# A change to a kernel

A Trainium2 kernel in raw Bass. Each change is traced through the code before it is run; then its result is given, and at the end why.

## The inputs

From the reference program:

~~~python
D_MODEL = 1024
BATCH = 1
SEQ = 256
DEPTH = 1
DEC_BATCH = 8
DEC_SEQ = 8
PAST_LEN = 2048
PAGE_SIZE = 128
RET_HEADS = 4
RET_DK = 128
RET_DV = 256
RET_QK = RET_HEADS * RET_DK
RET_V = RET_HEADS * RET_DV
ROPE_BASE = 10000.0
SSM_INNER = 2 * D_MODEL
SSM_HEADDIM = 64
SSM_HEADS = SSM_INNER // SSM_HEADDIM
SSM_GROUPS = 4
SSM_DSTATE = 128
CONV_WIDTH = 4
CONV_DIM = SSM_INNER + 2 * SSM_GROUPS * SSM_DSTATE
DT_MIN = 0.001
DT_MAX = 0.1
CHUNK = 128
N_EXPERTS = 32
TOP_K = 4
D_FF = D_MODEL
SWIGLU_LIMIT = 7.0
SWIGLU_ALPHA = 1.702
MOE_BLOCK = 128
EPS = 1e-6
IN_PROJ_DIM = 2 * RET_QK + 2 * RET_V + SSM_INNER + CONV_DIM + SSM_HEADS + 2 * D_MODEL
kernel_name = 'retnet_mamba2_gptoss_hybrid_step'
~~~

The reference program's inputs, by name, type and shape:

~~~text
x_prompt: float32 [1, 256, 1024]
x_sample: float32 [8, 8, 1024]
state_ret: float32 [1, 8, 4, 128, 256]
state_ssm: float32 [1, 8, 32, 64, 128]
state_conv: float32 [1, 8, 3, 3072]
norm_mix: float32 [1, 1024]
w_in: float32 [1, 1024, 10272]
ret_norm: float32 [1, 4, 256]
w_out_ret: float32 [1, 1024, 1024]
conv_w: float32 [1, 4, 3072]
conv_b: float32 [1, 3072]
dt_bias: float32 [1, 32]
a_log: float32 [1, 32]
d_skip: float32 [1, 32]
ssm_norm: float32 [1, 2048]
w_out_ssm: float32 [1, 2048, 1024]
w_out: float32 [1, 1024, 1024]
norm_ffn: float32 [1, 1024]
w_router: float32 [1, 1024, 32]
b_router: float32 [1, 32]
w_gate_up: float32 [1, 32, 1024, 2048]
b_gate_up: float32 [1, 32, 2048]
w_down: float32 [1, 32, 1024, 1024]
b_down: float32 [1, 32, 1024]
norm_final: float32 [1024]
~~~

## The kernel

This version passes the check below. Parts that the changes do not touch are left out, as marked.

~~~python
from contextlib import ExitStack, contextmanager
import math
import numpy as np
import concourse.bass as bass
from concourse import mybir
F32 = mybir.dt.float32
BF16 = mybir.dt.bfloat16
I32 = mybir.dt.int32
U32 = mybir.dt.uint32
ALU = mybir.AluOpType
ACT = mybir.ActivationFunctionType
AX = mybir.AxisListType
P = 128
D_MODEL = 1024
SEQ, DEC_BATCH, DEC_SEQ, PAST_LEN = 256, 8, 8, 2048
TOKENS = SEQ + DEC_BATCH * DEC_SEQ
TILES = 3
ROWS = (128, 128, 64)
TOK0 = (0, 128, 256)
SAMPLE = slice(SEQ, TOKENS)
NS = DEC_BATCH * DEC_SEQ
RET_HEADS, RET_DK, RET_DV = 4, 128, 256
SSM_HEADS, HEADDIM, GROUPS, DSTATE = 32, 64, 4, 128
HPG = SSM_HEADS // GROUPS
GW = HPG * HEADDIM
INNER = SSM_HEADS * HEADDIM
# ... lines 27 to 32 left out
CH = 512
# ... lines 34 to 37 left out
LANES = 64
PAIRS = DEC_BATCH // 2
HS = PAIRS * DEC_SEQ
# ... lines 41 to 44 left out
SLOTS = 9
# ... lines 46 to 53 left out
def constants():
# ... lines 55 to 57 left out
    same = js // DEC_SEQ == is_ // DEC_SEQ
# ... lines 59 to 61 left out
    def rows(a):
# ... lines 63 to 71 left out
    parts = {
# ... lines 73 to 76 left out
        "upto_s": rows((js <= is_) & same),
        "ones_s": rows(same),
        "mask": np.where(i >= j, 0.0, NEG),
        "mask_s": rows(np.where((is_ >= js) & same, 0.0, NEG)),
        "decay": np.concatenate([np.where(i >= j, np.exp(lg[h] * np.maximum(i - j, 0)), 0.0) * scale
                                 for h in range(RET_HEADS)], 1),
        "decay_s": rows(np.concatenate([np.where((is_ >= js) & same, np.exp(lg[h] * np.maximum(is_ - js, 0)), 0.0)
# ... lines 84 to 91 left out
        "k_decay_s": rows(np.exp(lg[None] * (DEC_SEQ - 1.0 - loc[:, None])) * scale),
        "pair_rows": rows(np.arange(NS)[:, None] // DEC_SEQ % PAIRS == np.arange(PAIRS)[None]),
        "seq_rows": rows(np.arange(NS)[:, None] // DEC_SEQ == np.arange(DEC_BATCH)[None]),
# ... lines 95 to 106 left out
    at, n = {}, 0
    for name, a in parts.items():
        at[name] = n
# ... lines 110 to 112 left out
class Chain:
    def __init__(self, eng, sem):
        self.eng, self.sem, self.n, self.at = eng, sem, 0, 0
    def link(self, ins):
        ins.then_inc(self.sem, 1)
        self.n += 1
        self.eng.wait_ge(self.sem, self.at + self.n)
    @contextmanager
    def fori(self, count, links):
        with self.eng.Fori(0, count) as i:
            first = self.n
            self.at = i * links
            yield i
            assert self.n - first == links, (self.n - first, links)
# ... lines 127 to 131 left out
def program(nc, x_all, cst, parc, rowp, norm_final, w_in, w_out_ret, w_out_ssm, w_out, w_router,
# ... lines 133 to 135 left out
    with ExitStack() as ctx:
# ... lines 137 to 147 left out
        TEMPS = sb("TEMPS", [P, 4608])
        SMALL = sb("SMALL", [P, 1472])
        def const(name, width, r=P, start=0):
            return CST[0:r, C[name] + start:C[name] + start + width]
# ... lines 152 to 174 left out
        QKV = region(18432, 6144).rearrange("p (t n) -> p t n", t=TILES)
        XS = region(24576, 6144).rearrange("p (t n) -> p t n", t=TILES)
        BTOK = region(30720, 1536).rearrange("p (t n) -> p t n", t=TILES)
        QKT = region(32256, 2560).rearrange("p (h n) -> p h n", h=2 * RET_HEADS)
        QTD = region(34816, 768).rearrange("p (h n) -> p h n", h=RET_HEADS)
        O = region(35584, 3072).rearrange("p (t n) -> p t n", t=TILES)
# ... lines 181 to 185 left out
                  region(14848, 1024)]
        CROSS = region(20480, 2048)[0:NS, :]
        SSM_PR = region(35584, 2048)
        XDT = region(10752, 2048)
        XEND = region(12800, 2048)
        RET_PR = region(14848, 1024)
        Z = region(10752, 6144).rearrange("p (t n) -> p t n", t=TILES)
        YT = region(10752, 5120).rearrange("p (k n) -> p k n", k=16)
        OT = region(15872, 2560).rearrange("p (k n) -> p k n", k=8)
        SG = region(18432, 5120).rearrange("p (m n) -> p m n", m=16)
        MERGED = region(32768, 2560).rearrange("p (k n) -> p k n", k=KT)
        ROT = TEMPS[:, 0:2048].rearrange("p (a n) -> p a n", a=4)
# ... lines 198 to 205 stand in the diff
        SM = TEMPS[:, 4096:4608].rearrange("p (h n) -> p h n", h=RET_HEADS)
        SIL = [TEMPS[:, 2048 + 512 * s:2560 + 512 * s] for s in range(2)]
        SIL_SAMPLE = [region(34304, 512), TEMPS[:, 4096:4608]]
        SQ_HEAD = TEMPS[:, 3072:3328]
        SQ = TEMPS[:, 0:1024]
        o = 0
        def small(n):
            nonlocal o
            o += n
            assert o <= 1472
            return SMALL[:, o - n:o]
        RMS = small(32)
        DTW = small(96 * 6).rearrange("p (a n) -> p a n", a=6)
        DT, DTA, CUM, ECUM, TOEND, LNW = (DTW[:, n, :].rearrange("p (t h) -> p t h", t=TILES) for n in range(6))
# ... lines 220 to 224 left out
        DT_PARTS = TEMPS[:, 3072:3392]
        SUMS_LEFT = TEMPS[:, 3072:3392]
        CONV_TAIL = small(24 * 3).rearrange("p (m i) -> p m i", i=3)
        CONV_TAIL_S = PARC[:, 160:160 + 576].rearrange("p (m b i) -> p m b i", b=DEC_BATCH, i=TAPS - 1)
        PS = [ctx.enter_context(nc.psum_tensor(f"PS{n}", [P, 512], F32)) for n in range(8)]
# ... lines 230 to 234 left out
        dve_order, pool_order = sem("dve_order"), sem("pool_order")
# ... lines 236 to 251 left out
        masks_ready, cross_mm, upd_mm, upd_evac = (
            sem("masks_ready"), sem("cross_mm"), sem("upd_mm"), sem("upd_evac"))
# ... lines 254 to 260 left out
        UPTO16 = TEMPS[:, 2848:2976].bitcast(BF16)
        LOG = TEMPS[:, 2976:3072].rearrange("p (t n) -> p t n", n=N_EXPERTS)
# ... lines 263 to 268 left out
        STEPS = (4, 5, 2, 3, 0, 1)
# ... lines 270 to 278 left out
        def heads(ap, n, width):
            return ap.unsqueeze(2).to_broadcast([ap.shape[0], n, width])
# ... lines 281 to 290 left out
        def w_cols(w, start, width=CH):
            return w[:, start:start + width].rearrange("(k p) n -> p k n", p=P)
        def w_ds(w, at, width=CH):
            return w[:, bass.ds(at, width)].rearrange("(k p) n -> p k n", p=P)
        def sync_mixer(sp):
# ... lines 296 to 299 left out
            sp.dma_start(ROWP[:, :, :].rearrange("p a b -> p (a b)"), rowp.to_broadcast([P, 128])).then_inc(s_par, 16)
            sp.dma_start(W[0], w_cols(w_in, COL_XBC)).then_inc(s_w[0], 16)
            sp.dma_start(W[1], w_cols(w_in, COL_XBC + CH)).then_inc(s_w[1], 16)
# ... lines 303 to 305 left out
            def stream(col, rounds, used, per_chunk, before):
                for s in range(2 if before is not None else 0):
                    sp.wait_ge(*before[s])
                    sp.dma_start(W[s], w_cols(w_in, col + CH * s)).then_inc(s_w[s], 16)
                if rounds > 1:
                    with sp.Fori(0, rounds - 1) as j:
                        for s in range(2):
                            sp.wait_ge(used, j * (2 * per_chunk) + per_chunk * (s + 1))
                            sp.dma_start(W[s], w_ds(w_in, j * (2 * CH) + (col + CH * (s + 2)))).then_inc(s_w[s], 16)
# ... lines 315 to 321 left out
            def states_out(p):
                sp.wait_ge(upd_evac, 12 * (p + 1))
# ... lines 324 to 331 left out
            for s in range(2):
                sp.wait_ge(qkv_mm, 9 + 3 * s)
                sp.dma_start(W[s], w_cols(w_in, COL_Z + CH * s)).then_inc(s_w[s], 16)
            for i, (c, t) in enumerate(Z_TILES):
                r = ROWS[t]
                sp.wait_ge(z_staged, i + 1)
                sp.dma_start(z_dram[TOK0[t]:TOK0[t] + r, CH * c:CH * (c + 1)],
                             Z_STAGE[i % 2][0:r, :]).then_inc(s_z_out[i % 2], 16)
                if i == 2:
                    sp.dma_start(W[0], w_cols(w_in, COL_Z + CH * 2)).then_inc(s_w[0], 16)
                if i == 5:
                    sp.dma_start(W[1], w_cols(w_in, COL_Z + CH * 3)).then_inc(s_w[1], 16)
                if i == 9:
                    sp.dma_start(W[0], w_cols(w_in, COL_G)).then_inc(s_w[0], 16)
                if i == 11:
                    sp.dma_start(W[1], w_cols(w_in, COL_G + CH)).then_inc(s_w[1], 16)
# ... lines 348 to 378 left out
            sp.dma_start(W[1], w_cols(w_in, COL_GATES + CH)).then_inc(s_w[1], 16)
            states_out(3)
            sp.wait_ge(upd_mm, 48)
# ... lines 382 to 393 left out
            for s in range(2):
                sp.wait_ge(gate_mm, 4 + 4 * s)
                sp.dma_start(W[s], w_cols(w_in, COL_GATES + CH * (s + 2))).then_inc(s_w[s], 16)
            for s in range(2):
                sp.wait_ge(gate_mm, 12 + 4 * s)
                sp.dma_start(W[s], w_cols(w_out_ret, CH * s)).then_inc(s_w[s], 16)
# ... lines 400 to 406 left out
            for s in range(2):
                sp.wait_ge(ob_mm, 6 + 2 * s)
                sp.dma_start(W[s], w_cols(w_out, CH * s)).then_inc(s_w[s], 16)
        def tensor_mixer(pe):
# ... lines 411 to 451 left out
            for k in range(KT):
                part = slice(SSM_HEADS * (k % 4), SSM_HEADS * (k % 4 + 1))
                mm = pe.matmul(PS[3][part, 0:TOKENS], WDT[:, k, :], HT[:, k, :], start=(k < 4), stop=(k >= 4),
                               tile_position=(0, SSM_HEADS * (k % 4)))
# ... lines 456 to 477 left out
            def turned_sums():
                pe.wait_ge(turn_evac, turns_to("x", 11))
                for t in range(TILES):
                    r = ROWS[t]
                    for n in range(3):
                        mm = pe.matmul(PS[7][SSM_HEADS * n:SSM_HEADS * (n + 1), TOK0[t]:TOK0[t] + r], DTA[0:r, t, :],
                                       const("upto_s" if t == 2 else "upto", r, r), start=True, stop=True,
                                       tile_position=(0, SSM_HEADS * n))
                mm.then_inc(cum_mm, 1)
            turned = {}
            for place, (kind, i) in enumerate(BESIDE_QKV):
# ... lines 489 to 515 left out
                if kind == "qk":
# ... lines 517 to 519 left out
                    for h in range(RET_HEADS):
                        mm = pe.transpose(quads(bank)[:, h, 0:r],
                                          QKV[0:r, t, 512 * half + P * h:512 * half + P * (h + 1)],
# ... lines 523 to 531 left out
            def front(u):
                t, g = UNITS[u]
                r = ROWS[t]
                tok = slice(TOK0[t], TOK0[t] + r)
# ... lines 536 to 538 left out
                pe.matmul(PS[4][0:r, P * (u % 2):P * (u % 2) + r], XBC[:, 16 + g, tok], XBC[:, 20 + g, tok],
                          start=True, stop=True)
                for h in range(HPG):
                    mm = pe.matmul(quads(PS[h // 4])[0:r, h % 4, 0:r],
                                   ONE_HEAD[0:96, HPG * g + h:HPG * g + h + 1].to_broadcast([96, r]),
                                   SUMS_T[0:96, tok], start=True, stop=True)
                    if h % 4 == 3:
                        mm.then_inc(seg_mm, 1)
            def back(u):
                t, g = UNITS[u]
                r = ROWS[t]
                cols = slice(GW * g, GW * (g + 1))
# ... lines 551 to 554 left out
                for h in range(HPG):
                    at = GW * g + HEADDIM * h
                    mm = pe.matmul(PS[5][0:r, HEADDIM * h:HEADDIM * (h + 1)], SEG[0:r, u % 2, h, 0:r],
                                   XDT[0:r, at:at + HEADDIM], start=True, stop=True)
                if t == 1:
                    pe.matmul(PS[6][0:r, :], XBC[:, 20 + g, P:2 * P], SSM_PR[:, cols], start=True, stop=True)
                if t < 2:
                    mm = pe.matmul(PS[7][:, :], BTOK[0:r, t, P * g:P * (g + 1)], XEND[0:r, cols],
# ... lines 563 to 583 left out
            def scores(t, bank):
                r = ROWS[t]
                tok = slice(TOK0[t], TOK0[t] + r)
                for h in range(RET_HEADS):
                    mm = pe.matmul(quads(bank)[0:r, h, 0:r], QKT[:, RET_HEADS + h, tok], QKT[:, h, tok],
                                   start=True, stop=True)
                mm.then_inc(score_mm, 1)
            def retain(t, banks):
                r = ROWS[t]
                pe.wait_ge(score_ready, t + 1)
                for h in range(RET_HEADS):
                    mm = pe.matmul(banks[h // 2][0:r, RET_DV * (h % 2):RET_DV * (h % 2 + 1)], SM[0:r, h, 0:r],
                                   QKV[0:r, t, 1024 + RET_DV * h:1024 + RET_DV * (h + 1)], start=(h % 2 == 0),
                                   stop=(t == 0), skip_group_check=True)
                return mm
            def retain_carried(banks):
                pe.wait_ge(qtd_ready, 1)
                pe.wait_ge(ret_evac, 2)
                for h in range(RET_HEADS):
                    mm = pe.matmul(banks[h // 2][:, RET_DV * (h % 2):RET_DV * (h % 2 + 1)], QTD[:, h, 0:P],
                                   RET_PR[:, RET_DV * h:RET_DV * (h + 1)], start=False, stop=True,
                                   skip_group_check=True)
                return mm
            def retain_sample():
                pe.wait_ge(score_ready, 3)
                for half in range(2):
                    for h in range(RET_HEADS):
                        mm = pe.matmul(CROSS_RET[HS * h:HS * (h + 1), RET_DV * half:RET_DV * (half + 1)],
                                       SM[0:NS, h, HS * half:HS * (half + 1)],
                                       QKV[0:NS, 2, 1024 + RET_DV * h:1024 + RET_DV * (h + 1)],
                                       start=(half == 0), stop=False, tile_position=(0, HS * h),
                                       skip_group_check=True)
                mm.then_inc(ret_mm, 1)
            def keep(t):
                pe.wait_ge(kdec_ready, t + 1)
                for h in range(RET_HEADS):
                    mm = pe.matmul(PS[3 + h // 2][:, RET_DV * (h % 2):RET_DV * (h % 2 + 1)],
                                   KDEC[:, P * h:P * (h + 1)],
                                   QKV[:, t, 1024 + RET_DV * h:1024 + RET_DV * (h + 1)], start=True, stop=True)
# ... lines 623 to 633 left out
            def g_unit(i, part=None):
                s, t = G_UNITS[i]
                if part != 1:
                    pe.wait_ge(s_w[s], 16 * 8)
                    if i >= 1:
                        pe.wait_ge(sil_ready, i)
                ks = range(KT) if part is None else range(4 * part, 4 * part + 4)
                mm = by_token(G_OUT, t, W[s], HT, ks)
                if part != 0:
                    mm.then_inc(g_mm, 1)
            def cross(p):
                pe.wait_ge(masks_ready, 2 * p + 1)
                for half in range(2):
                    at = (2 * p + half) % 5
                    pe.wait_ge(*moved_in(2 * p + half))
                    tok = slice(HS * half, HS * (half + 1))
                    for g in range(GROUPS):
                        pe.matmul(CROSS_SSM[half][HS * g:HS * (g + 1), :], CTM[p % 2][:, g, tok],
                                  SSM_IN[at][:, GW * g:GW * (g + 1)], start=(p == 0), stop=(p == PAIRS - 1),
                                  tile_position=(0, HS * g), skip_group_check=True)
                    for h in range(RET_HEADS):
                        mm = pe.matmul(CROSS_RET[HS * h:HS * (h + 1), RET_DV * half:RET_DV * (half + 1)],
                                       QTM[p % 2][:, h, tok], RET_IN[at][:, RET_DV * h:RET_DV * (h + 1)],
# ... lines 657 to 683 stand in the diff
            pe.wait_ge(ret_evac, 4)
# ... lines 685 to 694 stand in the diff
                if n >= 4:
                    pe.wait_ge(turn2_evac, n - 3)
                if kind == "y":
                    pe.wait_ge(y_scaled, t + 1)
                src = XS if kind == "y" else O
                for m in range(4):
                    mm = pe.transpose(quads(TURN_BANKS[n % 4])[:, m, 0:r],
                                      src[0:r, t, P * (4 * q + m):P * (4 * q + m + 1)], const("ident", r, r))
                mm.then_inc(turn2_mm, 1)
            for i in range(16):
                s, m = i // 4 % 2, i % 4
                if m == 0:
# ... lines 707 to 711 left out
                elif i == 4:
                    pe.wait_ge(upd_evac, 48)
# ... lines 714 to 749 left out
            def turn_half(t, half, bank):
                r = ROWS[t]
                pe.wait_ge(x1_ready, 3 * half + t + 1)
                for k in range(4):
                    at = CH * half + P * k
# ... lines 755 to 771 left out
        def token_parts(bank, t):
            if ROWS[t] == P:
                return [(slice(0, CH), bank[:, :])]
            return [(slice(CH // 2 * h, CH // 2 * (h + 1)), bank[NS * h:NS * (h + 1), 0:CH // 2]) for h in range(2)]
        def scalar_mixer(act):
            summed = 0
            def square_sum(src, r, col, sink):
# ... lines 779 to 782 left out
                act.activation(sink, src, ACT.Square, accum_out=RMS[0:r, col:col + 1]).then_inc(squares, 1)
# ... lines 784 to 792 left out
            with act.Fori(0, 3) as j:
                for s in range(2):
                    for m in range(4):
# ... lines 796 to 799 left out
                        act.activation(raw[:, TAPS - 1:PROMPT_RAW], PS[4 * s + m][:, 0:SEQ], ACT.Copy)
                        act.activation(
                            raw[:, PROMPT_RAW + 1:RAW].rearrange("p (b i) -> p b i", b=DEC_BATCH)[:, :, TAPS - 1:],
                            PS[4 * s + m][:, SAMPLE].rearrange("p (b i) -> p b i", b=DEC_BATCH),
                            ACT.Copy).then_inc(raw_ready, 1)
# ... lines 805 to 809 left out
            for place, (kind, i) in enumerate(BESIDE_QKV):
                if kind in ("x", "b", "qk"):
                    act.wait_ge(turn_mm, turns_to(kind, i))
                    bank = turn_bank(kind)
                    if kind == "x":
                        t, q = i // 4, i % 4
                        dst, src = XS[0:ROWS[t], t, CH * q:CH * (q + 1)], bank[0:ROWS[t], :]
                    elif kind == "b":
                        dst, src = BTOK[0:ROWS[i], i, :], bank[0:ROWS[i], :]
                    else:
                        t, half = i // 2, i % 2
                        dst = QKT[:, 4 * half:4 * half + 4, TOK0[t]:TOK0[t] + ROWS[t]]
                        src = quads(bank)[:, :, 0:ROWS[t]]
                    act.activation(dst, src, ACT.Copy).then_inc(turn_evac, 1)
                if place % 2 == 1:
                    tile = place // 2
                    c, t = tile // 3, tile % 3
# ... lines 827 to 832 stand in the diff
                    act.activation(ECUM, TOEND, ACT.Exp).then_inc(dt_logs, 1)
                    act.wait_ge(dt_arg, 2)
                    act.activation(LNW, CUM, ACT.Ln).then_inc(dt_logs, 1)
                if place == 11:
                    act.wait_ge(cum_read, 1)
                    for lo, hi, r in ((0, 2, P), (2, 3, NS)):
                        act.activation(ECUM[0:r, lo:hi, :], CUM[0:r, lo:hi, :], ACT.Exp)
                        act.activation(TOEND[0:r, lo:hi, :], TOEND[0:r, lo:hi, :], ACT.Exp)
                    act.activation(DEC_P, DEC_P, ACT.Exp)
                    act.activation(DEC_S, DEC_S, ACT.Exp).then_inc(cum_exp, 1)
            def decays(u):
                r = ROWS[UNITS[u][0]]
                for half in range(2):
# ... lines 846 to 849 left out
            for u in range(len(UNITS)):
# ... lines 851 to 856 left out
                for cols, src in token_parts(PS[2 + u % 2], t):
                    ins = act.activation(Z_STAGE[u % 2][0:ROWS[t], cols], src, ACT.Copy)
                ins.then_inc(z_staged, 1)
            for t in range(2):
                act.wait_ge(ret_evac, 2 * t + 1)
                for h in range(RET_HEADS):
                    square_sum(O[:, t, RET_DV * h:RET_DV * (h + 1)], P, 4 + 4 * t + h, SQ_HEAD)
# ... lines 864 to 867 left out
            def silu_of(i):
# ... lines 869 to 874 left out
                for cols, src in token_parts(G_OUT, t):
                    dst = SIL[whole % 2] if t < 2 else SIL_SAMPLE[s]
                    ins = act.activation(dst[0:r, cols], src, ACT.Silu)
# ... lines 878 to 882 left out
            for half in range(2):
                for g in range(GROUPS):
                    ins = act.activation(CROSS[HS * half:HS * (half + 1), GW * g:GW * (g + 1)],
                                         CROSS_SSM[half][HS * g:HS * (g + 1), :], ACT.Copy)
            ins.then_inc(sample_y, 1)
            silu_of(4)
            for half in range(2):
                for h in range(RET_HEADS):
                    ins = act.activation(O[HS * half:HS * (half + 1), 2, RET_DV * h:RET_DV * (h + 1)],
                                         CROSS_RET[HS * h:HS * (h + 1), RET_DV * half:RET_DV * (half + 1)], ACT.Copy)
# ... lines 893 to 895 left out
            for h in range(RET_HEADS):
                square_sum(O[0:NS, 2, RET_DV * h:RET_DV * (h + 1)], NS, 12 + h, SQ_HEAD[0:NS, :])
# ... lines 898 to 909 left out
            for t in range(TILES):
                r = ROWS[t]
                act.wait_ge(z_used, t + 1)
                for g in range(GROUPS):
                    square_sum(XS[0:r, t, GW * g:GW * (g + 1)], r, 16 + 4 * t + g, SQ[0:r, 0:GW])
# ... lines 915 to 919 left out
        def rms_of(dve, chain, lo, hi, width, nth, n_squares):
# ... lines 921 to 923 left out
            dve.wait_ge(deviation, nth)
            chain.link(dve.reciprocal(v, v))
        def vector_mixer(dve, chain):
# ... lines 927 to 931 left out
            for n in range(6):
# ... lines 933 to 935 left out
                dve.tensor_tensor(HT[:, k0:k0 + 4, TOK0[t]:TOK0[t] + r], quads(PS[n])[:, :, 0:r],
                                  heads(norm_mix[:, k0:k0 + 4], 4, r), ALU.mult).then_inc(ht_ready, 1)
# ... lines 938 to 945 left out
            for k in range(0, KT, 2):
                dve.tensor_tensor(HT[:, k:k + 2, :], HT[:, k:k + 2, :],
                                  PS[7][:, 0:TOKENS].unsqueeze(1).to_broadcast([P, 2, TOKENS]),
# ... lines 949 to 977 left out
            dve.scalar_tensor_tensor(TOEND, DT, -1.0, DT, ALU.mult, ALU.min).then_inc(dt_arg, 1)
# ... lines 979 to 981 left out
            chain.link(dve.tensor_scalar(TOEND, CUM, -1.0, None, ALU.add))
            chain.link(dve.tensor_tensor(TOEND, ECUM, TOEND, ALU.subtract))
            chain.link(dve.reciprocal(ECUM, CUM))
            chain.link(dve.tensor_tensor(TOEND, TOEND, ECUM, ALU.mult))
            dve.wait_ge(dt_logs, 3)
            chain.link(dve.tensor_tensor(LNW, LNW, TOEND, ALU.add))
            chain.link(dve.scalar_tensor_tensor(DT, DT, 0.0, LNW, ALU.max, ALU.add))
            dve.scalar_tensor_tensor(DTA, DT, -1.0, NA.unsqueeze(1).to_broadcast([P, TILES, 32]),
                                     ALU.mult, ALU.mult).then_inc(dta_ready, 1)
            def rotate(t):
                r = ROWS[t]
                dve.wait_ge(qkv_evac, 3 + t + 1)
                qk = QKV[0:r, t, 0:1024].rearrange("p (h e n) -> p h e n", h=8, e=2)
                lo, hi = qk[:, :, 0, :], qk[:, :, 1, :]
                cos, sin = (const(n, 64, r, 64 * t).unsqueeze(1).to_broadcast([r, 8, 64]) for n in ("cos", "sin"))
# ... lines 997 to 1010 left out
            for lo, hi, r in ((0, 2, P), (2, 3, NS)):
                dve.tensor_tensor(TOEND[0:r, lo:hi, :],
# ... lines 1013 to 1051 left out
            def weigh(u):
# ... lines 1053 to 1057 left out
                dve.tensor_tensor(v, v, cb.unsqueeze(1).to_broadcast([r, HPG, r]), ALU.mult).then_inc(wts_ready, 1)
            def spread(ap):
                return heads(ap, HPG, HEADDIM)
            def by_head(ap):
                return ap.rearrange("p (h n) -> p h n", h=HPG)
            def take(u):
                t, g = UNITS[u]
                r = ROWS[t]
                cols = slice(GW * g, GW * (g + 1))
                dve.wait_ge(back_mm, u + 1)
                if t == 2:
                    dve.tensor_tensor(XS[0:r, t, cols], XS[0:r, t, cols], PS[5][0:r, :], ALU.add).then_inc(y_evac, 1)
                    return
                chain.link(dve.tensor_tensor(XS[0:r, t, cols], XS[0:r, t, cols], PS[5][0:r, :], ALU.add))
                if t == 1:
                    dve.tensor_tensor(by_head(TMP[0:r, :]), by_head(PS[6][0:r, :]),
                                      spread(ECUM[0:r, t, HPG * g:HPG * (g + 1)]), ALU.mult)
                    chain.link(dve.tensor_tensor(by_head(SSM_PR[:, cols]), by_head(SSM_PR[:, cols]),
                                                 spread(DEC_P[:, HPG * g:HPG * (g + 1)]), ALU.mult))
                    dve.tensor_tensor(XS[0:r, t, cols], XS[0:r, t, cols], TMP[0:r, :], ALU.add)
                    dve.tensor_tensor(SSM_PR[:, cols], SSM_PR[:, cols], PS[7][:, :], ALU.add).then_inc(y_evac, 1)
                else:
                    dve.tensor_copy(SSM_PR[:, cols], PS[7][:, :]).then_inc(y_evac, 1)
# ... lines 1081 to 1094 left out
            def o_out(t, banks):
                r = ROWS[t]
                for e in range(2):
                    ins = dve.tensor_copy(O[0:r, t, CH * e:CH * (e + 1)], banks[e][0:r, :])
# ... lines 1099 to 1105 left out
            for e in range(2):
                ins = dve.tensor_copy(RET_PR[:, CH * e:CH * (e + 1)], PS[3 + e][:, :])
# ... lines 1108 to 1112 left out
            for h in range(RET_HEADS):
                cols = slice(RET_DV * h, RET_DV * (h + 1))
                ins = dve.scalar_tensor_tensor(RET_PR[:, cols], RET_PR[:, cols], RET_GAMMA[h] ** P,
                                               PS[3 + h // 2][:, RET_DV * (h % 2):RET_DV * (h % 2 + 1)],
# ... lines 1117 to 1119 left out
            def gated(i):
# ... lines 1121 to 1123 left out
                src = SIL[whole % 2] if t < 2 else SIL_SAMPLE[s]
                dve.wait_ge(sil_ready, i + 1)
                for e in range(2):
                    v = O[0:r, t, CH * s + RET_DV * e:CH * s + RET_DV * (e + 1)]
                    col = 4 + 4 * t + 2 * s + e
                    ins = dve.scalar_tensor_tensor(v, v, RMS[0:r, col:col + 1],
                                                   src[0:r, RET_DV * e:RET_DV * (e + 1)], ALU.mult, ALU.mult)
                ins.then_inc(sil_used, 1)
            rms_of(dve, chain, 4, 12, RET_DV, 2, 3 + 8)
            for p in range(PAIRS):
                dve.wait_ge(cross_mm, 2 * p + 2)
                for n, u in enumerate(STEPS):
                    if u in (2, 0):
                        for half in range(2):
                            b, at = p + PAIRS * half, (2 * p + half) % 5
                            for g in (u, u + 1):
                                v = by_head(SSM_IN[at][:, GW * g:GW * (g + 1)])
                                ins = dve.tensor_tensor(v, v, spread(DEC_S[:, b, HPG * g:HPG * (g + 1)]), ALU.mult)
                        chain.link(ins)
                    for half in range(2):
                        at, nth = (2 * p + half) % 5, 6 * p + n
                        bank = PS[3 + 2 * (nth % 2) + half]
                        dve.wait_ge(upd_mm, 2 * nth + half + 1)
                        if u < 4:
                            v = SSM_IN[at][:, GW * u:GW * (u + 1)]
                            ins = dve.tensor_tensor(v, v, bank[:, :], ALU.add)
                        else:
                            for e in range(2):
                                h = 2 * (u - 4) + e
                                v = RET_IN[at][:, RET_DV * h:RET_DV * (h + 1)]
                                ins = dve.scalar_tensor_tensor(v, v, RET_GAMMA[h] ** DEC_SEQ,
                                                               bank[:, RET_DV * e:RET_DV * (e + 1)],
                                                               ALU.mult, ALU.add)
                        ins.then_inc(upd_evac, 1)
                gated((0, 1, 3, 4)[p])
            dve.wait_ge(sample_y, 1)
            chain.link(dve.tensor_tensor(CROSS.rearrange("p (h n) -> p h n", n=HEADDIM),
                                         CROSS.rearrange("p (h n) -> p h n", n=HEADDIM),
                                         heads(ECUM[0:NS, 2, :], SSM_HEADS, HEADDIM), ALU.mult))
            chain.link(dve.tensor_tensor(XS[0:NS, 2, :], XS[0:NS, 2, :], CROSS, ALU.add))
            rms_of(dve, chain, 12, 16, RET_DV, 3, 3 + 12)
# ... lines 1165 to 1170 left out
            rms_of(dve, chain, 16, 28, GW, 4, 15 + 12)
            for t in range(TILES):
                r = ROWS[t]
                for g in range(GROUPS):
                    v = XS[0:r, t, GW * g:GW * (g + 1)]
                    ins = dve.tensor_scalar(v, v, RMS[0:r, 16 + 4 * t + g:17 + 4 * t + g], None, ALU.mult)
                ins.then_inc(y_scaled, 1)
            for n, (kind, t, q) in enumerate(TURNED):
# ... lines 1179 to 1181 left out
                dve.tensor_tensor(dst[:, 4 * q:4 * q + 4, TOK0[t]:TOK0[t] + r], quads(TURN_BANKS[n % 4])[:, :, 0:r],
                                  heads(wt[:, 4 * q:4 * q + 4], 4, r), ALU.mult).then_inc(turn2_evac, 1)
# ... lines 1184 to 1193 left out
            def x1(half, t):
                r = ROWS[t]
                dve.wait_ge(out_mm, 3 * half + t + 1)
                for cols, src in token_parts(PS[4 * half + t], t):
                    v = X[0:r, t, CH * half + cols.start:CH * half + cols.stop]
                    ins = dve.tensor_tensor(v, v, src, ALU.add)
# ... lines 1200 to 1206 left out
            dve.tensor_tensor(WR[:, :, :], WR[:, :, :], heads(norm_ffn, KT, N_EXPERTS), ALU.mult).then_inc(wr_ready, 1)
            dve.memset(LOG[NS:P, 2, :], 0.0)
            dve.tensor_copy(UPTO16[:, 0:P], const("before", P))
# ... lines 1210 to 1218 left out
        def pool_mixer(pool, chain):
# ... lines 1220 to 1234 left out
                        pool.tensor_copy(CONV_TAIL_S[:, mt, :, :].squeeze(1),
                                         raw_s[:, :, DEC_SEQ:DEC_SEQ + TAPS - 1]).then_inc(tails_done, 1)
            pool.wait_ge(toend_ready, 1)
            for u, (t, g) in enumerate(UNITS):
                r = ROWS[t]
                cols = slice(GW * g, GW * (g + 1))
                hs = slice(HPG * g, HPG * (g + 1))
                if u == 0:
                    pool.wait_ge(turn_evac, turns_to("x", 11))
                if u >= 4:
                    pool.wait_ge(back_mm, u - 3)
                def by_head(ap):
# ... lines 1247 to 1254 stand in the diff
                if t == 0:
                    pool.wait_ge(rotated, 3)
                    pool.wait_ge(turn_evac, 21)
                else:
                    pool.wait_ge(ret_mm, 2 * t)
                pool.tensor_tensor(KDEC[0:r, :].rearrange("p (h n) -> p h n", h=RET_HEADS),
                                   QKV[0:r, t, 512:1024].rearrange("p (h n) -> p h n", h=RET_HEADS),
                                   heads(const("k_decay_s" if t == 2 else "k_decay", RET_HEADS, r), RET_HEADS, P),
                                   ALU.mult).then_inc(kdec_ready, 1)
            pool.wait_ge(kdec_ready, 3)
            pool.wait_ge(seg_exp, 24)
            pool.wait_ge(back_mm, 12)
            def masks_across(p):
# ... lines 1268 to 1277 stand in the diff
                if p >= 1:
                    pool.wait_ge(cross_mm, 2 * p)
                masks_across(p + 1)
                pool.wait_ge(upd_mm, 12 * (p + 1))
                masks_update(p + 1)
        RING = [region(SLOT * PHYS[n], SLOT) for n in range(SLOTS)]
        NF_SLOT = CHUNKS * (N_EXPERTS - 1) % SLOTS
        FIRST_XG = PS[5]
        H2 = region(32768, 3072).rearrange("p (t n) -> p t n", t=TILES)
        BIAS_F32 = region(35584, 2048)
        BIAS = TEMPS[:, 3072:4096].bitcast(BF16)
        B_DOWN = X[NS:P, 2, 0:CH]
# ... lines 1290 to 1309 left out
        def temp(n):
# ... lines 1311 to 1313 left out
            return TEMPS[:, o - n:o]
# ... lines 1315 to 1390 left out
        ACC = PS[0:5]
        G_BANK, L_BANK, Y_BANK = PS[5], PS[6], PS[7]
        LAST = N_EXPERTS - 1
        EARLY = 16
# ... lines 1395 to 1403 left out
        def parts_of(e):
# ... lines 1405 to 1407 left out
            first, n = (0, EARLY) if k < EARLY else (EARLY + 1, N_EXPERTS - 2 - EARLY)
            k -= first
            up = CHUNKS * k - 2 if k else 0
            down = CHUNKS * k + 8 if k < n - 1 else CHUNKS * n - 2
            return first > 0, up, down
# ... lines 1413 to 1445 left out
        def sync_experts(sp):
# ... lines 1447 to 1451 left out
            def load(late, chunk):
                slot = slot_of(late, chunk)
                for e in ON_LINE:
# ... lines 1455 to 1460 left out
                    if down <= chunk < down + 2:
                        to, rows = down_slot(slot), down_rows(w_down[e], chunk - down)
                        if e == LAST and chunk == down + 1:
                            sp.dma_start(to[:, 0:2, :], rows[:, 0:2, :]).then_inc(s_slot[slot], 16)
                            sp.dma_start(to[:, 2:4, :], rows[:, 2:4, :]).then_inc(s_last, 16)
                        else:
                            sp.dma_start(to, rows).then_inc(s_slot[slot], 16)
# ... lines 1468 to 1481 left out
            to, rows = down_slot(slot_of(False, SLOTS)), down_rows(w_down[0], SLOTS - parts_of(0)[2])
            sp.wait_ge(half_used, 1)
            sp.dma_start(to[:, 0:2, :], rows[:, 0:2, :]).then_inc(s_last, 16)
            sp.wait_ge(line.slot_used, 1)
            sp.dma_start(to[:, 2:4, :], rows[:, 2:4, :]).then_inc(s_slot[slot_of(False, SLOTS)], 16)
# ... lines 1487 to 1508 left out
            sp.dma_start(NF, norm_final.to_broadcast([P, D_MODEL])).then_inc(s_par, 16)
# ... lines 1510 to 1514 left out
        def tensor_experts(pe):
            ident = const("ident", P)
            def logits(ks, first):
                for k in ks:
                    part = slice(N_EXPERTS * (k % 4), N_EXPERTS * (k % 4 + 1))
                    mm = pe.matmul(PS[7][part, 0:TOKENS], WR[:, k, :], H2T[:, k, :], start=first, stop=not first,
                                   tile_position=(0, N_EXPERTS * (k % 4)))
# ... lines 1522 to 1548 left out
            def rows(n, bank):
                pe.wait_ge(pick_ready, n)
                for t in range(TILES):
                    r = ROWS[t]
                    for h in range(2):
                        mm = pe.matmul(bank[LANES * h:LANES * (h + 1), :], PICK[n % 2][0:r, t, :],
                                       X[0:r, t, CH * h:CH * (h + 1)], start=(t == 0), stop=(t == TILES - 1),
                                       tile_position=(0, LANES * h))
# ... lines 1557 to 1669 left out
            def down_biases():
                pe.wait_ge(all_ready, 2)
                for t in range(TILES):
                    for h in range(2):
                        at = NS + N_EXPERTS * h
                        out = ACC[2 * t + h][:, :] if t < 2 else ACC[4][NS * h:NS * (h + 1), :]
                        pe.matmul(out, GATES_T[N_EXPERTS * h:N_EXPERTS * (h + 1), TOK0[t]:TOK0[t] + ROWS[t]],
                                  B_DOWN[N_EXPERTS * h:N_EXPERTS * (h + 1), :], start=False, stop=True,
                                  tile_position=(at, 0 if t < 2 else NS * h), skip_group_check=True)
# ... lines 1679 to 1741 left out
        def scalar_experts(act):
# ... lines 1743 to 1749 left out
            for n in range(3):
                rows = slice(32 * n, 32 * n + 32)
                act.dma_start(BIAS_F32[rows, :], b_gate_up).then_inc(s_bias, 16)
            for h in range(2):
                act.dma_start(B_DOWN[N_EXPERTS * h:N_EXPERTS * (h + 1), :],
                              b_down[:, CH * h:CH * (h + 1)]).then_inc(s_bias, 16)
# ... lines 1756 to 1770 left out
            def rows_of(n, bank):
                act.wait_ge(rows_mm, n)
                act.activation(XG, bank[:, :], ACT.Copy).then_inc(line.gathered, 1)
# ... lines 1774 to 1776 left out
            def act_out(of):
                act.activation(ACTT, halves(G_BANK), ACT.Copy, scale=1.0 / ALPHA).then_inc(of.actt_ready, 1)
            def y_block(of):
                act.activation(YB, Y_BANK[:, :], ACT.Copy).then_inc(of.y_ready, 1)
# ... lines 1781 to 1815 left out
            for t in range(TILES):
                r = ROWS[t]
                for h in range(2):
                    act.wait_ge(end_mm, 2 * t + h + 1 if t < 2 else 5)
                    src = ACC[2 * t + h][:, :] if t < 2 else ACC[4][NS * h:NS * (h + 1), :]
# ... lines 1821 to 1827 left out
        def vector_experts(dve, chain):
# ... lines 1829 to 1895 left out
                return dve.tensor_scalar(token, token_f, 2.0, const("half", 1), ALU.mult, ALU.add)
# ... lines 1897 to 1911 left out
            dve.tensor_tensor(IN_LANE, const("lanes", LANES).unsqueeze(1).to_broadcast([P, choices, LANES]),
                              heads(LANE, choices, LANES), ALU.is_equal).then_inc(places_ready, 1)
# ... lines 1914 to 2014 left out
            with dve.Fori(0, n_loop) as j:
                dve.tensor_copy(SELB[0:96, :],
                                SELECT[0:96, bass.ds(j, 1)].to_broadcast([96, LANES])).then_inc(select_ready, 1)
# ... lines 2018 to 2025 left out
            for t in range(TILES):
# ... lines 2027 to 2034 left out
                for h in range(2):
                    src = ACC[2 * t + h][:, :] if t < 2 else ACC[4][NS * h:NS * (h + 1), :]
# ... lines 2037 to 2153 left out
~~~

## The check

Each version is built for the chip and then run in the instruction-level simulator with its race detector on. The run must end, and the outputs must be finite and agree with the reference within bounds. A version can fail by a data race, a semaphore race, a deadlock, NaN or inf, wrong values, a read of memory that it has not written, or a refusal by the build. The simulator fills memory that was never written with NaN and refuses most reads of bytes that still belong to an earlier tile.

## Change 1, to the kernel above

~~~diff
--- before.py
+++ after.py
@@ -198,8 +198,8 @@
         SEG = TEMPS[:, 0:2048].rearrange("p (s h n) -> p s h n", s=2, h=HPG)
         CTM = [TEMPS[:, 256 * s:256 * s + 256].rearrange("p (g n) -> p g n", g=4) for s in range(2)]
         QTM = [TEMPS[:, 256 * s + 512:256 * s + 768].rearrange("p (g n) -> p g n", g=4) for s in range(2)]
-        BM = TEMPS[0:NS, 1024:1536]
-        KM = TEMPS[0:NS, 1536:2048]
+        BM = TEMPS[:, 1024:1536]
+        KM = TEMPS[:, 1536:2048]
         Z_STAGE = [TEMPS[:, 2048 + 512 * s:2560 + 512 * s] for s in range(2)]
         TMP = TEMPS[:, 3072:3584]
         KDEC = TEMPS[:, 3584:4096]
@@ -657,27 +657,28 @@
                                        start=False, stop=(p == PAIRS - 1), tile_position=(0, HS * h),
                                        skip_group_check=True)
                     mm.then_inc(cross_mm, 1)
-            def update(p, n):
-                u, nth = STEPS[n], 6 * p + n
-                banks = PS[3 + 2 * (nth % 2):5 + 2 * (nth % 2)]
-                if n == 0:
+            def update(p, j):
+                first = 6 * p + 2 * j
+                if j == 0:
                     pe.wait_ge(masks_ready, 2 * p + 2)
-                if nth >= 2:
-                    pe.wait_ge(upd_evac, 2 * nth - 2)
-                heads_of = [None] if u < 4 else [2 * (u - 4), 2 * (u - 4) + 1]
-                for e, h in enumerate(heads_of):
-                    for half in range(2):
-                        tok = slice(HS * half, HS * (half + 1))
-                        if u < 4:
-                            mm = pe.matmul(banks[half][:, :], BM[tok, P * u:P * (u + 1)],
-                                           XEND[tok, GW * u:GW * (u + 1)], start=True, stop=True,
-                                           tile_position=(HS * half, 0))
-                        else:
-                            mm = pe.matmul(banks[half][:, RET_DV * e:RET_DV * (e + 1)], KM[tok, P * h:P * (h + 1)],
-                                           QKV[tok, 2, 1024 + RET_DV * h:1024 + RET_DV * (h + 1)],
-                                           start=True, stop=True, tile_position=(HS * half, 0))
-                        if e == len(heads_of) - 1:
-                            mm.then_inc(upd_mm, 1)
+                if first:
+                    pe.wait_ge(upd_evac, 2 * first)
+                for e in range(2 if j == 0 else 1):
+                    for i in range(2):
+                        u = STEPS[2 * j + i]
+                        for half in range(2):
+                            at = NS * i + HS * half
+                            tok, bank = slice(at, at + HS), PS[3 + 2 * i + half]
+                            if u < 4:
+                                mm = pe.matmul(bank[:, :], BM[tok, P * u:P * (u + 1)], XEND[tok, GW * u:GW * (u + 1)],
+                                               start=True, stop=True, tile_position=(at, 0))
+                            else:
+                                h = 2 * (u - 4) + e
+                                mm = pe.matmul(bank[:, RET_DV * e:RET_DV * (e + 1)], KM[tok, P * h:P * (h + 1)],
+                                               QKV[tok, 2, 1024 + RET_DV * h:1024 + RET_DV * (h + 1)],
+                                               start=True, stop=True, tile_position=(at, 0))
+                            if u < 4 or e == 1:
+                                mm.then_inc(upd_mm, 1)
             pe.wait_ge(ret_evac, 3)
             g_unit(0)
             retain_sample()
@@ -685,10 +686,10 @@
             between = [((1, 0), (1, 1)), ((2, None), (3, 0)), ((3, 1), (4, 0)), ((4, 1), (5, None))]
             for p in range(PAIRS):
                 cross(p)
-                for n in range(6):
-                    update(p, n)
-                    if n in (1, 3):
-                        g_unit(*between[p][n // 2])
+                for j in range(3):
+                    update(p, j)
+                    if j < 2:
+                        g_unit(*between[p][j])
             def turn_tile(n):
                 kind, t, q = TURNED[n]
                 r = ROWS[t]
@@ -827,6 +828,8 @@
                     act.wait_ge(qkv_mm, tile + 1)
                     for cols, src in token_parts(PS[4 * (c % 2) + t], t):
                         ins = act.activation(QKV[0:ROWS[t], t, CH * c + cols.start:CH * c + cols.stop], src, ACT.Copy)
+                        if t == 2 and c == 3:
+                            ins = act.activation(QKV[NS:P, t, CH * c + cols.start:CH * c + cols.stop], src, ACT.Copy)
                     ins.then_inc(qkv_evac, 1)
                 if place == 4:
                     act.wait_ge(dt_arg, 1)
@@ -1247,8 +1250,9 @@
                     return ap.rearrange("p (h n) -> p h n", h=HPG)
                 x = by_head(XS[0:r, t, cols])
                 pool.tensor_tensor(by_head(XDT[0:r, cols]), x, heads(DT[0:r, t, hs], HPG, HEADDIM), ALU.mult)
-                chain.link(pool.tensor_tensor(by_head(XEND[0:r, cols]), x, heads(TOEND[0:r, t, hs], HPG, HEADDIM),
-                                              ALU.mult))
+                upper = NS if t == 2 and g % 2 else 0
+                chain.link(pool.tensor_tensor(by_head(XEND[upper:upper + r, cols]), x,
+                                              heads(TOEND[0:r, t, hs], HPG, HEADDIM), ALU.mult))
                 pool.tensor_tensor(x, x, heads(d_skip[0:r, hs], HPG, HEADDIM), ALU.mult).then_inc(xdt_ready, 1)
             for t in range(TILES):
                 r = ROWS[t]
@@ -1268,10 +1272,20 @@
                 cols = const("seq_cols", NS, P, NS * p).unsqueeze(1).to_broadcast([P, 4, NS])
                 pool.tensor_tensor(CTM[p % 2], XBC[:, 20:24, SAMPLE], cols, ALU.mult)
                 pool.tensor_tensor(QTM[p % 2], QTD[:, :, P:], cols, ALU.mult).then_inc(masks_ready, 1)
+            def pairs(ap):
+                return ap.rearrange("p (a i n) -> p i a n", i=2, n=P)
             def masks_update(p):
-                row = const("pair_rows", 1, NS, p).to_broadcast([NS, 512])
-                pool.tensor_tensor(BM, BTOK[0:NS, 2, :], row, ALU.mult)
-                pool.tensor_tensor(KM, KDEC[0:NS, :], row, ALU.mult).then_inc(masks_ready, 1)
+                row = const("pair_rows", 1, NS, p)
+                for i in range(2):
+                    rows = slice(NS * i, NS * (i + 1))
+                    chain.link(pool.tensor_tensor(pairs(BM)[rows, i], pairs(BTOK[0:NS, 2, :])[:, i],
+                                                  row.unsqueeze(2).to_broadcast([NS, 2, P]), ALU.mult))
+                for i in range(2):
+                    rows, cols = slice(NS * i, NS * (i + 1)), slice(256 * i, 256 * (i + 1))
+                    ins = pool.tensor_tensor(KM[rows, cols], KDEC[0:NS, cols], row.to_broadcast([NS, 256]), ALU.mult)
+                    if i == 0:
+                        chain.link(ins)
+                ins.then_inc(masks_ready, 1)
             masks_across(0)
             masks_update(0)
             for p in range(PAIRS - 1):
~~~

### Trace

1. The diff, hunk by hunk.
- Hunk 1: `BM` and `KM` grow from partitions 0:64 to 0:128 of `TEMPS`, same columns.
- Hunk 2: `update` handles two steps per call, four row tiles at `at` = 0, 32, 64, 96, banks PS[3..6]; touches `upd_mm`, `upd_evac`, `masks_ready`.
- Hunk 3: the loop runs `j` 0..2, with `g_unit(*between[p][j])` for j < 2.
- Hunk 4: ScalarE also writes `QKV[64:128, 2, 1536:2048]` when t = 2, c = 3.
- Hunk 5: GpSimd writes `XEND` at partitions 64:128 for t = 2 and odd g.
- Hunk 6: `masks_update` writes `BM` and `KM` in two partition halves, with three `chain.link` calls.

2. Bank mapping. The reader uses `PS[3 + 2 * (nth % 2) + half]` with nth = 6p + n and u = STEPS[n]. In the new code n = 2j + i, so nth % 2 = i and the bank `PS[3 + 2 * i + half]` agrees. For p = 0: j = 0 gives u = 4, 5; j = 1 gives u = 2, 3; j = 2 gives u = 0, 1. Each row tile has a bank of its own: 0→PS3, 32→PS4, 64→PS5, 96→PS6. The Trainium skill, "TensorE: Matmul & The Clock Gate", requires the tile row to equal the operands' start partition, at 0/32/64/96; `tok` starts at `at` for both operands and `tile_position=(at, 0)` matches.

3. `upd_mm`. For j = 0, e = 0 increments nothing and e = 1 increments four times in the order (i, half) = (0,0), (0,1), (1,0), (1,1). The reader waits `2 * nth + half + 1` = 1, 2, 3, 4 for p = 0, and by the increment for a bank both e = 0 and e = 1 matmuls into it have been issued earlier; matmuls complete in program order. j = 1 gives 5..8, j = 2 gives 9..12. The last call reaches 48, which matches `sp.wait_ge(upd_mm, 48)` and the pool's `12 * (p + 1)`.

4. `upd_evac`. The call writes all four banks, so all earlier evacuations must be done. `2 * first` is 4 for (0,1), 8 for (0,2), 12 for (1,0), 44 for (3,2). The reader has made 2·nth increments before step nth, so the count is exact. Can VectorE read PS3 while TensorE still writes it? At `upd_mm` = 1 the remaining matmuls go to PS4, PS5, PS6 only.

5. First call. The old code wrote PS3, PS4 at nth = 0 and PS5, PS6 at nth = 1, both without an `upd_evac` wait; the same four banks are now written after the same `masks_ready` ≥ 2 wait, with no wait formerly standing between the two steps.

6. Deadlock? Evacuation 2·first needs `cross_mm` ≥ 2p + 2 and `upd_mm` values already issued. At (p+1, 0) the wait is 12(p+1), made before `gated`. At (p+1, 1) it needs `gated((0,1,3,4)[p])` past its `sil_ready` wait. The g units stay after steps 1 and 3 as before: gated(1) needs unit 1, finished in p = 0; gated(3) at the end of p = 2 needs unit 3, finished at (2, 0). No printed cycle forms.

7. Moving operand for u = 4, 5. u = 4 has i = 0, h = 0, 1, partitions 0:64, columns 1024:1536. u = 5 has i = 1, h = 2, 3, partitions 64:128, columns 1536:2048, which is c = 3. Hunk 4 writes exactly this: `token_parts` gives two parts of 64 partitions × 256 columns, to columns 1536:1792 and 1792:2048 of `QKV[64:128, 2]`. One source starts at partition 0 with output at 64; the existing copy already maps source 64 to output 0, and both starts lie on quadrant edges. `ins` is rebound, so `qkv_evac` still rises once per tile, on the last copy. The existing read of `QKV[0:NS, 2, ...]` in `retain_sample` depends on the same tile; the wait that orders it is left out. `rotate` touches only columns 0:1024.

8. `XEND`. Steps with i = 1 are u = 3 and 1, the odd groups, read at partitions 64:128; u = 2 and 0 are read at 0:64. Hunk 5 writes odd g of tile 2 at 64:128, so every read has a writer. Does the write overtake a reader? Rows 64:128 of those columns are read by `back` of tile 1, same g. The guard is `pool.wait_ge(back_mm, u - 3)`; with four groups a tile, unit u − 4 has the same columns, though `UNITS` itself is left out. `back` does not read `XEND` for t = 2.

9. Operand legality in hunk 5. Both inputs start at partition 0, the output at 64. The Trainium skill, "VectorE: DVE Perf Modes", says the back end compares the start partitions of the inputs; they are equal here. Whether a GpSimd output may start in another partition than its inputs the Trainium skill does not say outright, so this stays an open risk of refusal.

10. `BM`. `pairs` splits 512 columns as a·256 + i·128 + n, so index i holds groups i and 2 + i. i = 0 writes rows 0:64 for groups 0, 2; i = 1 writes rows 64:128 for groups 1, 3, from `BTOK[0:64, 2]`. `update` reads `BM[tok, 128u:128(u+1)]` at rows 64:128 for u = 3, 1 and rows 0:64 for u = 2, 0. All shapes are [64, 2, 128]. The mask row and the source both start at partition 0, and token order within each half is kept.

11. `KM`. i = 0 writes rows 0:64, columns 0:256 (heads 0, 1); i = 1 rows 64:128, columns 256:512 (heads 2, 3), as u = 5 reads them. The last write increments `masks_ready` once, so the count 2p + 2 holds, and the three earlier writes are each waited on by `chain.link`. No printed `chain.fori` surrounds them.

12. New bytes `TEMPS[64:128, 1024:2048]`. They alias `SEG` slot 1 and `ROT`. `pool.wait_ge(seg_exp, 24)` and `pool.wait_ge(back_mm, 12)` precede the first mask, covering all SEG writers and readers; `rotated` ≥ 3 covers `ROT`. Rewrites wait `upd_mm` ≥ 12(p+1). The later `SQ` ends at column 1024. No space is added.

13. Weighing. Banks, counts and every partition-and-column pair of writer and reader agree, and no certain fault was found. The riskiest new access is the GpSimd write to `XEND[64:128]`, ordered by `pool.wait_ge(back_mm, u - 3)`; its shifted output partition is the remaining chance of a refusal. Second comes the ordering of the extra ScalarE copy, carried by `ins.then_inc(qkv_evac, 1)`. The version is expected to pass.

Verdict before the run: it passes the check (chance of passing: 80 in 100).

### Result

The version failed with a data race.

~~~text
RaceCondition: Serialization hazard (Pool instruction with Q7 core 0 writing SBUF partitions 64-79 then Pool instruction with Q7 core 4 writing SBUF partitions 64-79): the earlier instruction is Pool instruction #123 and engine Pool is only synchronized with Pool instructions through #122 when the current instruction issues; two Q7 cores both reading, or both writing, the same 16 SBUF partitions at the same time can corrupt data and hang the Pool engine (seen on trn2 hardware). Make the Pool engine wait for the earlier instruction's completion before it issues the current one.
Earlier instruction:
I-8191 :  PL TensorTensor wait:S[pool_order]>=15 out=[dt.float32@TEMPS_set+296704:[[4608, 64], [1, 256]]] in=[dt.float32@TEMPS_set+3840:[[4608, 64], [1, 256]], dt.float32@CST_set+3016:[[3549, 64], [0, 256]]] op=AluOpType.mult  update:S[masks_ready]++1
Current instruction:
I-8192 :  PL TensorTensor out=[dt.float32@TEMPS_set+256:[[4608, 128], [1, 256]]] in=[dt.float32@ARENA_set+17408:[[38912, 128], [320, 4], [1, 64]], dt.float32@CST_set+2432:[[3549, 128], [0, 4], [1, 64]]] op=AluOpType.mult 
~~~

## Trying a fix

The message sets Pool instruction #123, the earlier one, against the next. #123 waits for `pool_order` at 15 (12 unit links plus 3 in `masks_update(0)`), writes `KM` rows 64:128 and adds to `masks_ready`, so it is the i = 1 write. Its output starts at partition 64, so core 0 serves 64-79. The current instruction writes `CTM` from partition 0 in `masks_across(1)`, where core 4 serves 64-79. `chain.link` covers only i = 0, hence "through #122". The shifted `KM` rows of the change set this off. Disjoint columns do not help, because the hazard goes by partitions. At p = 1 and 2 the wait on `cross_mm` at 2p covers only `cross(p-1)`, so the slip recurs. Pool must await the last write of every `masks_update`. `masks_ready` already counts it: `masks_update(p)` brings 2p + 2. A wait inside the function covers all callers without a second increment. The other shifted writes, `BM` and odd `XEND`, are linked before and after.

~~~diff
--- before.py
+++ after.py
@@ -1287,4 +1287,5 @@
                         chain.link(ins)
                 ins.then_inc(masks_ready, 1)
+                pool.wait_ge(masks_ready, 2 * p + 2)
             masks_across(0)
             masks_update(0)
~~~

The increments run 1, 2 for p = 0 and end at 8 for p = 3, so each wait needs exactly the last `KM` write and all before it. Pool waits only for its own issued work, as with `kdec_ready`, so no cycle arises, and later increments follow the wait. No space or count changes. The remaining risk is a fault hidden behind this one, in the row tiles of `update` or in left-out code after the masks; it looks modest. Chance of passing: 87 in 100.

The patched version passed the check.

The pass confirms that Pool's wait on `masks_ready` cures the `KM`-`CTM` hazard; the patched version was not run on a chip. It gives up the overlap of those writes. Whether the wait is needed after `masks_update(3)` too rests on left-out code, since no printed `masks_across` follows it. "linked before and after" is false for odd `XEND`: the unlinked `XDT` write directly precedes it, though on partitions 0:64. "12 unit links" rests on the left-out `UNITS`.

## Why change 1 failed

The deciding rule is the message's: two Q7 cores must not both write, or both read, the same 16 partitions at once, whatever the columns. The Trainium skill, "GPSIMD Engine Reference", says that consecutive Pool instructions do not hold the cores back. Before the change `KM` was written at 0:64 from 0:64, so each partition kept one core. The message reports possible corruption and hangs on trn2; no chip run was made here.

The trace in hindsight. Step 11 stopped short at "the three earlier writes are each waited on by `chain.link`". That sentence is true, but the fourth write, the shifted one to `KM[64:128]`, was checked only for TensorE's `masks_ready` count. Its successor on GpSimd was never visited, although the printed code shows `masks_update(0)` followed by `masks_across(p + 1)` with no wait for p = 0. The contrast was a clue: the other shifted writes, `BM` at i = 1 and `XEND` at `upper`, each have a link after them, and this one has none.

Step 9 treated a shifted output only as "an open risk of refusal" and did not ask which core then writes partitions 64:128. Step 12 compared bytes only, and the hazard is by partition. Step 13 ranked `XEND` as riskiest; the patched version keeps that write unchanged, so neither the refusal nor a race arose there in the check.

To carry over. The Q7 cores are counted from the start partition of the operand. When two GpSimd instructions start operands at different partitions, so that different cores both write, or both read, the same 16 partitions, check that the pool waits for the earlier one's completion before it issues the later one, even if the columns differ. This holds whichever of the two is the shifted one. A read of what another core wrote needs such a wait too. An increment that only another engine waits on does not by itself do this.
